# A change to a kernel

A Trainium2 kernel in raw Bass. Each change is traced through the code before it is run; then its result is given, and at the end why.

## The inputs

From the reference program:

~~~python
D_MODEL = 1024
BATCH = 1
SEQ = 256
DEPTH = 2
N_A_LAYERS = DEPTH // 2
N_B_LAYERS = DEPTH - N_A_LAYERS
N_DENSE = (DEPTH + 1) // 2
N_MOE = DEPTH // 2
CONV_K = 31
N_HEADS = 16
HEAD_DIM = D_MODEL // N_HEADS
MOBA_BLOCK = 256
MOBA_TOPK = 3
Q_CHUNK = 32
D_FF = ((8 * D_MODEL // 3 + 255) // 256) * 256
N_EXPERTS = 8
TOP_K_EXPERTS = 2
D_FF_EXPERT = 7 * D_MODEL // 2
ALPHA = (2.0 * DEPTH) ** 0.25
BETA = (8.0 * DEPTH) ** -0.25
LN_EPS = 1e-5
NEG_INF = -1e30
ADA_INIT = 0.5
DEPTH_2 = 1
CHUNK = 64
N_PREV_CHUNKS = 8
BAND = (N_PREV_CHUNKS + 1) * CHUNK
HEAD_DIM_2 = 64
N_HEADS_ATTN = 8
N_HEADS_RWKV = 8
D_ATTN = N_HEADS_ATTN * HEAD_DIM_2
D_RWKV = N_HEADS_RWKV * HEAD_DIM_2
REL_CLIP = 128
DECAY_LORA = 64
AAA_LORA = 64
MV_LORA = 32
GATE_LORA = 160
N_GROUPS = 4
EXPERTS_PER_GROUP = 8
N_EXPERTS_2 = N_GROUPS * EXPERTS_PER_GROUP
TOP_K_IN_GROUP = 2
D_EXPERT = 256
D_PLE = 256
DEEPNORM_ALPHA = (2 * DEPTH_2) ** 0.25
DEEPNORM_BETA = (8 * DEPTH_2) ** -0.25
Q0 = 0
def setup_inputs(seed=0):
    out = dict(first_inputs(seed))
    for name, value in second_inputs(seed + 1).items():
        if name != "x":
            out[name + "_2"] = value
    return out
def setup_inputs(seed=0):
    import zlib
    import numpy as np
    out = dict(_drawn_inputs(seed))
    spreads = {}
    factors = {'ada_b': 3.056,
     'conv_in_b': 4.486,
     'conv_dw_b': 4.397,
     'conv_norm_b': 5.362,
     'conv_out_b': 3.159,
     'kv_ada_b': 4.901,
     'router_b': 2.863,
     'rel_bias_2': 36.92,
     'decay_up_2': 7.658,
     'aaa_base_2': 6.919,
     'k_k_2': 54.183,
     'k_a_2': 8.0,
     'r_k_2': 3.43,
     'gn_g_2': 29.677,
     'gn_b_2': 38.956,
     'router_grp_bias_2': 8.0,
     'router_exp_bias_2': 21.713,
     'w_branch_attn_2': 2.682}
    for name, (base, spread) in spreads.items():
        noise = np.random.default_rng([zlib.crc32(name.encode()), seed]).standard_normal(out[name].shape)
        drawn = base * np.exp(spread * noise) if base else spread * noise
        out[name] = jnp.asarray(drawn.astype(out[name].dtype))
    for name, factor in factors.items():
        out[name] = (out[name] * factor).astype(out[name].dtype)
    return out
~~~

## The kernel

This version passes the check below. Parts that the changes do not touch are left out, as marked.

~~~python
import math
from contextlib import ExitStack
import concourse.bass as bass
from concourse import mybir
F32 = mybir.dt.float32
F32R = mybir.dt.float32r
I32 = mybir.dt.int32
ALU = mybir.AluOpType
ACT = mybir.ActivationFunctionType
AX = mybir.AxisListType.X
P = 128
UNIT = 2048
PE_BLOCKS = 3
SLOTS = 128
RAW, SPLIT = 6, 3
# ... lines 16 to 25 left out
            self.sems[name] = self.ctx.enter_context(self.nc.semaphore(name.replace(" ", "_")))
        return self.sems[name]
    def mark(self, label, sem, value):
        self.marks[label] = (sem, value)
    def at(self, label):
        if label not in self.marks and not self.known:
            return self.sem("stored"), 1
        sem, value = self.marks.get(label) or self.known[label]
        return self.sem(sem), value
class Engine:
    def __init__(self, tally, eng, name):
        self.t, self.eng, self.name = tally, eng, name
        self.stage = "start"
        self.last = None
    def tick(self, label=None):
        name = f"{self.name} {self.stage}"
        self.t.count[name] = self.t.count.get(name, 0) + 1
        self.last = (name, self.t.count[name])
        if label:
            self.t.mark(label, *self.last)
        return self.t.sem(name)
    def own(self):
        return self.t.sem(self.last[0]), self.last[1]
# ... lines 49 to 52 left out
        self.per = together * f // 512
# ... lines 54 to 61 left out
    at, n = {}, 0
# ... lines 63 to 68 left out
        at[name] = n
        n += rows
    return at, n
def block_pair(nc, A, out, known):
    D, S = 1024, A["x"].shape[1]
    KT, TT = D // P, S // P
    DEPTH = A["ada_w"].shape[0]
    ALPHA = (2.0 * DEPTH) ** 0.25
    HEADS, HEADS2, DA = 16, 8, 512
# ... lines 78 to 87 left out
    def add(key, w, c0, cols=256, kt=KT, split=True, r0=0):
        src = w[r0:r0 + kt * P, c0:c0 + cols].rearrange("(k p) n -> p k n", p=P)
        units.append((key, split, kt, cols, src))
# ... lines 91 to 106 left out
    late = [("ada", 1, j) for j in range(8)]
    def down(j):
        add(("ffn2", j), w2, 0, D, 2, r0=256 * j)
        for _ in range(3):
            if late:
                key = late.pop(0)
# ... lines 113 to 133 left out
    for n in range(m1.N):
        e, c = divmod(n, m1.per)
        for h in range(2):
            for what, c0 in ((0, 512 * c), (2, m1.f + 512 * c)):
                src = w13[e, 512 * h:512 * h + 512, c0:c0 + 512].rearrange("(k p) n -> p k n", p=P)
                moe_src[m1.first + m1.unit(n, what + h)] = [src[:, 2 * i:2 * i + 2, :] for i in range(2)]
            src = w2[e, 512 * c + 256 * h:512 * c + 256 * h + 256, :].rearrange("(k p) n -> p k n", p=P)
# ... lines 141 to 166 left out
    for n in range(m2.N):
        for h in range(2):
# ... lines 169 to 172 left out
            src = A["exp_down_2"][0][2 * n + h].rearrange("(k p) n -> p k n", p=P)
            moe_src[m2.first + m2.unit(n, 4 + h)] = [src[:, i:i + 1, :] for i in range(2)]
    for j in range(4):
        add(("pg", j), A["ple_gate_2"][0], 256 * j)
    add(("pp", 0), A["ple_proj_2"][0], 0, D, 2)
    at_unit = {u[0]: n for n, u in enumerate(units)}
    split_before = [0]
    for u in units:
        split_before.append(split_before[-1] + u[1])
    with ExitStack() as ctx:
# ... lines 183 to 188 stand in the diff
        bank = [ctx.enter_context(nc.psum_tensor(f"bank{i}", [P, 512], F32)) for i in range(8)]
        xT = sb("xT", [P, KT, S])
        arena = nc.sbuf_base
        Hh, Hl = sb("Hh", [P, KT, S], F32R), sb("Hl", [P, KT, S], F32R)
        g_at = nc.sbuf_base
        Gh, Gl = sb("Gh", [P, KT, S], F32R), sb("Gl", [P, KT, S], F32R)
        GhF = nc.alloc_sbuf_tensor_at("GhF", [P, KT, S], F32, offset=g_at)
        GlF = nc.alloc_sbuf_tensor_at("GlF", [P, KT, S], F32, offset=g_at + 4 * KT * S)
        tA, tB, tD, scr, tC = (sb(n, [P, KT, S]) for n in ("tA", "tB", "tD", "scr", "tC"))
        xg_hi = nc.alloc_sbuf_tensor_at("xg_hi", [P, 8, KT, P], F32R, offset=arena)
        xg_lo = nc.alloc_sbuf_tensor_at("xg_lo", [P, 8, KT, P], F32R, offset=arena + 4 * 8 * KT * P)
        cols = sb("cols", [P, KT, NROW])
        mods = sb("mods", [P, NV, KT])
        uT_at = nc.sbuf_base
        uT = sb("uT", [P, KT, PAD + S])
        psel = nc.alloc_sbuf_tensor_at("psel", [P, TT, 8 * P], F32R, offset=uT_at)
        gb = sb("gb", [P, KT])
        ident = sb("ident", [P, P])
        means = sb("means", [P, P])
# ... lines 208 to 213 stand in the diff
        fold = sb("fold", [P, len(FOLDS), 2, KT])
        alibi = sb("alibi", [P, 3 * P])
        pr = sb("pr", [P, 3, 3 * P])
# ... lines 217 to 219 left out
        before = sb("before", [P, P])
        slots = sb("slots", [P, 8 * P])
        part = sb("part", [P, 1])
        lower = sb("lower", [P, 8, 8])
        EM, GM = 32, 4
        pselT_at = nc.sbuf_base
# ... lines 226 to 231 stand in the diff
        RT = pr[:, :, :].rearrange("p a b -> p (a b)")[:, 0:12 * TT * EM].rearrange("p (r a e) -> p r a e", r=12, a=TT)
        m_iu = sb("m_iu", [P, P])[:, :]
        eLC = sb("eLC", [P, 4, 4])
# ... lines 235 to 237 left out
        mask = sb("mask", [P, 9, GM])
# ... lines 239 to 241 left out
        raw_landed = [ctx.enter_context(nc.semaphore(f"raw_landed{i}")) for i in range(RAW)]
        for i in range(RAW):
# ... lines 244 to 246 left out
        def weights(n):
            key, split, kt, c, _ = units[n]
            if split:
                s = split_before[n] % SPLIT
                return view(ring_hi, s, kt, c), view(ring_lo, s, kt, c)
# ... lines 252 to 258 stand in the diff
            b = GROUPS[group][i % len(GROUPS[group])]
            if T.occupant.get(b):
                pe.eng.wait_ge(*T.at("ev " + T.occupant[b]))
            T.occupant[b] = job
            T.banks[job] = b
            return bank[b]
        def ps(job):
            return bank[T.known.get("bank", {}).get(job, 0)]
# ... lines 267 to 280 left out
        flat = lambda t: t[:, :, :].rearrange("p a b -> p (a b)")
        uF = flat(uT)
        rel = prT[0:HEADS2, 0, :]
        du, gu1, gu2 = (flat(scr)[:, 512 * i:512 * i + 512] for i in range(3))
# ... lines 285 to 287 left out
        prF, prTF, sF, gF = flat(pr), flat(prT), flat(scr), flat(GhF)
        m_su, m_sl16, m_d16 = (alibi[:, P * i:P * i + P] for i in range(3))
        m_o32, m_o64, m_d64 = prF[:, 1024:1152], prTF[:, 1024:1152], uF[:, 2048:2176]
        four = lambda t: t.rearrange("p (i n) -> p i n", i=4)
        bc4 = lambda m: m.unsqueeze(1).to_broadcast([P, 4, P])
# ... lines 293 to 305 stand in the diff
        hid = [flat(tC)[:, 1024 + 512 * i:1536 + 512 * i] for i in range(2)]
        p_in = uF[:, 0:512].rearrange("p (a d) -> p a d", a=TT)
        cpad = scr[:, 0, :].rearrange("p (k m) -> p k m", k=KT)
        pairs = [(0, p) for p in range(12)] + [(2, p) for p in range(4)] + [(1, p) for p in range(12)]
        at_pair = {p: n for n, p in enumerate(pairs)}
# ... lines 311 to 314 left out
        def split_hi(act, upto):
            while nxt["act"] <= min(upto, len(units) - 1):
# ... lines 317 to 320 left out
                key, split, kt, c, _ = units[n]
# ... lines 322 to 327 left out
                nc.scalar.activation(ring_hi[:, i % SPLIT, 0:kt * c], ring_raw[:, n % RAW, 0:kt * c],
                                     ACT.Copy).then_inc(T.sem("hi_done"), 1)
        def split_lo(dve, upto):
            while nxt["dve"] <= min(upto, len(units) - 1):
# ... lines 332 to 335 left out
                key, split, kt, c, _ = units[n]
# ... lines 337 to 348 left out
        def attention(pe, name, heads, Q, K, V, between=None):
            mm = nc.tensor.matmul
            bank_o = {}
            for i in range(heads + 3):
                if i < heads:
# ... lines 354 to 359 left out
                    mm(b[:, P:3 * P], Q[r, k, P:S], K[r, k, :], start=True, stop=True).then_inc(pe.tick(f"mm {name} s {h}"), 1)
# ... lines 361 to 370 left out
                if i >= 3:
                    h = i - 3
                    k, r = h // 2, slice(64 * (h % 2), 64 * (h % 2) + 64)
                    if h % 2 == 0:
                        bank_o[k] = take(pe, f"{name} o {k}", "C")
# ... lines 376 to 378 left out
                    hs = slice(64 * h, 64 * h + 64)
                    mm(b[r, 0:S], V[:, 0, hs], prT[:, h % 3, 0:2 * P], start=True, stop=False,
                       skip_group_check=True)
                    mm(b[r, P:S], V[:, 1, hs], prT[:, h % 3, 2 * P:3 * P], start=False, stop=True,
                               skip_group_check=True).then_inc(pe.tick(f"mm {name} o {h}"), 1)
# ... lines 384 to 391 stand in the diff
            def each(n, one):
                def body(b):
                    for i in range(n):
                        last = one(b, i)
                    return last
                return body
            pe.eng.wait_ge(*T.at("lora landed"))
            for j in range(2):
# ... lines 400 to 404 left out
                def gate(b, i):
                    mm(b[:, i * S:(i + 1) * S], blk(gu1, i), tB[:, 5, :], start=True, stop=False)
                    return mm(b[:, i * S:(i + 1) * S], blk(gu2, i), tB[:, 6, :], start=False, stop=True)
                job(f"gg {j}", each(2, gate), ["sigmoid g"])
            pe.eng.wait_ge(*T.at("chunk masks"))
            for a in range(TT):
                job(f"vtok {a}", each(4, lambda b, i: nc.tensor.transpose(
                    b[:, i * P:(i + 1) * P], tB[:, i, a * P:(a + 1) * P], ident[:, :])), ["mix 7"])
            for name, tile, w in (("ss", lambda k: tC[:, k, :], "k squared"), ("rk", lambda k: tC[:, k, :], "r k")):
                for j in range(2):
# ... lines 415 to 499 stand in the diff
                                                                   tile(2 * j + i), start=True, stop=True)), [w])
        def rwkv_act(act):
# ... lines 502 to 504 left out
            run(tB[0:64, 7, :], tB[0:64, 4, :], ACT.Tanh).then_inc(act.tick("tanh w"), 1)
            run(tB[:, 5:7, :], tB[:, 5:7, :], ACT.Sigmoid).then_inc(act.tick("sigmoid g"), 1)
            for j in range(2):
# ... lines 508 to 516 left out
                run(gg[:, 2 * j:2 * j + 2, :], ps(f"gg {j}")[:, :].rearrange("p (k t) -> p k t", k=2),
                             ACT.Copy).then_inc(act.tick(f"ev gg {j}"), 1)
            T.mark("w a g", *act.last)
            for a in range(TT):
                act.eng.wait_ge(*T.at(f"mm vtok {a}"))
                run(Vtok[:, a, :], ps(f"vtok {a}")[:, :], ACT.Copy).then_inc(act.tick(f"ev vtok {a}"), 1)
# ... lines 523 to 530 left out
            run(GhF[:, 0:4, :], four(uF[:, 0:1024]), ACT.Exp).then_inc(act.tick(), 1)
            run(GhF[:, 4:8, :], four(uF[:, 0:1024]), ACT.Exp, scale=-1.0).then_inc(act.tick(), 1)
            run(four(uF[:, 1024:2048]), four(uF[:, 1024:2048]), ACT.Exp).then_inc(act.tick(), 1)
            ends = GhF[:, 0:4, :].rearrange("p k (c t) -> p k c t", t=64)[:, :, :, 63]
# ... lines 535 to 578 stand in the diff
                act.eng.wait_ge(*T.at(f"mm gv {j}"))
                run(GhF[:, 4 + 2 * j:6 + 2 * j, :], ps(f"gv {j}")[:, :].rearrange("p (k t) -> p k t", k=2),
# ... lines 581 to 583 left out
            run(Gh[:, 0:4, :], yT, ACT.Copy).then_inc(act.tick("Gh wb"), 1)
        def rwkv_dve(dve):
# ... lines 586 to 597 left out
            for k in range(4):
                for c in range(4):
                    cs = slice(64 * c, 64 * c + 64)
                    nc.vector.tensor_tensor_scan(uF[:, 256 * k + 64 * c:256 * k + 64 * c + 64],
                                                          ones[:, 0:64], tC[:, k, cs], 0.0, ALU.mult, ALU.add).then_inc(dve.tick(), 1)
# ... lines 603 to 628 left out
            tt(rt_, rt_, GhF[:, 0:4, :], ALU.mult).then_inc(dve.tick(), 1)
            tt(kt_, kt_, GhF[:, 4:8, :], ALU.mult).then_inc(dve.tick(), 1)
            tt(bt_, bt_, GhF[:, 4:8, :], ALU.mult).then_inc(dve.tick(), 1)
            stt(at_.rearrange("p k t -> p (k t)"), at_.rearrange("p k t -> p (k t)"), -1.0,
                         uF[:, 1024:2048], ALU.mult, ALU.mult).then_inc(dve.tick(), 1)
            T.mark("decayed", *dve.last)
            for j in range(2):
                s = slice(2 * j, 2 * j + 2)
                dve.eng.wait_ge(*T.at(f"mm rk {j}"))
# ... lines 638 to 698 stand in the diff
                dve.eng.wait_ge(*T.at("mm gm 1"))
                stt(o, ps(f"gm {j}")[:, :], -1.0 / 64, o, ALU.mult, ALU.add).then_inc(dve.tick(f"ev gm {j}"), 1)
# ... lines 701 to 704 left out
            tt(yT, yT, GhF[:, 4:8, :], ALU.mult).then_inc(dve.tick(), 1)
            dve.eng.wait_ge(*dve.own())
            for k in range(4):
                ts(yT[:, k, :], yT[:, k, :], col("gn_g_2", k), col("gn_b_2", k), ALU.mult, ALU.add).then_inc(dve.tick(), 1)
            dve.eng.wait_ge(*dve.own())
            tt(yT, yT, bonus, ALU.add).then_inc(dve.tick(), 1)
            dve.eng.wait_ge(*dve.own())
            tt(yT, yT, gg, ALU.mult).then_inc(dve.tick("y out"), 1)
            dve.eng.wait_ge(*T.at("Gh wb"))
            tt(Gh[:, 4:8, :], yT, Gh[:, 0:4, :].bitcast(F32), ALU.subtract).then_inc(dve.tick("Gl wb"), 1)
# ... lines 715 to 739 left out
        def moe_pe(pe, m, H):
            mm, eng, nm = nc.tensor.matmul, pe.eng, m.name
            U, SB = m.first, split_before[m.first]
            tok = [ring[:, (SB + 2) % SPLIT, :].rearrange("p (a d) -> p a d", a=TT) for ring in (ring_hi, ring_lo)]
# ... lines 744 to 903 left out
        def moe_act(act, m):
            run, eng, nm = nc.scalar.activation, act.eng, m.name
            U, SB = m.first, split_before[m.first]
# ... lines 907 to 985 left out
        def moe_dve(dve, m):
            tt, ts, stt = nc.vector.tensor_tensor, nc.vector.tensor_scalar, nc.vector.scalar_tensor_tensor
            eng, nm, E = dve.eng, m.name, m.E
            U, SB = m.first, split_before[m.first]
# ... lines 990 to 1275 left out
        tiles = lambda t, n: [t[:, P * i:P * i + P] for i in range(n)]
# ... lines 1277 to 1317 left out
        def softmax_exp(act, name, heads, dst, between=None):
# ... lines 1319 to 1380 left out
        def _(eng):
# ... lines 1382 to 1388 left out
            flat = lambda ap: ap
# ... lines 1390 to 1438 left out
            def spread():
                sp.eng.wait_ge(*T.at("m1 done"))
                sp.eng.wait_ge(*T.at("rel ready"))
                for h in range(HEADS2):
                    row = rel[h:h + 1, :]
                    src = bass.AP(row.tensor, row.offset + P - 1, [list(row.ap[0]), [-1, P], [1, S]])
                    small_load("bias landed", relb[:, h, :], src)
            def lora():
                sp.eng.wait_ge(*T.at("z ln3 7"))
# ... lines 1448 to 1450 left out
                sp.eng.wait_ge(*T.at("gu2 cleared"))
                small_load("lora landed", gu2[96:P, :], A["gate_up_2"][0, P:P + 32, :])
            for n, (key, split, kt, c, src) in enumerate(units):
# ... lines 1454 to 1461 left out
                if key == ("rw", 7):
                    lora()
                if key == ("gb", 0):
                    sp.eng.wait_ge(*T.at("m1 done"))
                    small_load("m2 router landed", rw[:, :, 0:32], A["router_exp_2"][0].rearrange("(k p) n -> p k n", p=P))
                    small_load("m2 router landed", rw[:, :, 32:36], A["router_grp_2"][0].rearrange("(k p) n -> p k n", p=P))
                    small_load("m2 router landed", rbias[:, 0:32], A["router_exp_bias_2"].to_broadcast([P, 32]))
                    small_load("m2 router landed", rbias[:, 32:36], A["router_grp_bias_2"].to_broadcast([P, 4]))
# ... lines 1470 to 1475 stand in the diff
                        sp.eng.wait_ge(T.sem("hi_done"), split_before[m] + 1)
                        sp.eng.wait_ge(T.sem("lo_done"), split_before[m] + 1)
                    else:
                        sp.eng.wait_ge(T.sem("unit_done"), m + 1)
                if src is None:
                    for h in range(2):
                        part = moe_src[n][h]
                        dst = ring_raw[:, n % RAW, 1024 * h:1024 * h + 1024]
                        if len(part.shape) == 3:
                            dst = dst.rearrange("p (k n) -> p k n", k=part.shape[1])
                        eng.dma_start(dst, part).then_inc(raw_landed[n % RAW], 16)
                    continue
                dst = view(ring_raw, n % RAW, kt, c)
                half = kt // 2
                for h in range(2):
                    eng.dma_start(dst[:, h * half:(h + 1) * half, :], src[:, h * half:(h + 1) * half, :])\
                       .then_inc(raw_landed[n % RAW], 16)
            y = tB[:, :, :].rearrange("p (a k) t -> p a (k t)", a=TT)
            for a in range(TT):
                sp.eng.wait_ge(*T.at(f"out {a}"))
# ... lines 1496 to 1498 left out
        def _(eng):
# ... lines 1500 to 2348 left out
        A = {name: nc.dram_tensor(f"in_{name}", arrays[f"in_{name}"].shape,
                                  _mybir.dt.from_np(arrays[f"in_{name}"].dtype), kind="ExternalInput").ap()
             for name in _INS}
        out = nc.dram_tensor("out_0", inputs["x"].shape, _mybir.dt.float32, kind="ExternalOutput").ap()
        return nc, block_pair(nc, A, out, known)
    _, known = program({})
    nc, _ = program(known)
    r = _run(nc, [arrays], core_ids=[0])
    return r.results[0]["out_0"]
~~~

## The check

Each version is built for the chip and then run in the instruction-level simulator with its race detector on. The run must end, and the outputs must be finite and agree with the reference within bounds. A version can fail by a data race, a semaphore race, a deadlock, NaN or inf, wrong values, a read of memory that it has not written, or a refusal by the build. The simulator fills memory that was never written with NaN and refuses most reads of bytes that still belong to an earlier tile.

## Change 1, to the kernel above

~~~diff
--- before.py
+++ after.py
@@ -183,6 +183,7 @@
         T = Tally(nc, ctx, known)
         def sb(name, shape, dt=F32):
             return ctx.enter_context(nc.sbuf_tensor(name, shape, dt))
+        raw_at = -(-nc.sbuf_base // 32) * 32
         ring_raw = sb("ring_raw", [P, RAW, UNIT])
         ring_hi = sb("ring_hi", [P, SPLIT, UNIT], F32R)
         ring_lo = sb("ring_lo", [P, SPLIT, UNIT], F32R)
@@ -208,6 +209,7 @@
         mh_at = nc.sbuf_base
         mh = sb("mh", [P, 8, P], F32R)
         stat = nc.alloc_sbuf_tensor_at("stat", [P, 2, S], F32, offset=mh_at)
+        turn2 = nc.alloc_sbuf_tensor_at("turn2", [P, 512], F32, offset=mh_at + 2048)
         eps = sb("eps", [P, 2])
         warm = sb("warm", [P, 1])
         FOLDS = {"ffnin": (0, 0, 4, 3), "kv": (1, 2, 1, 0), "q": (1, 1, 1, 0), "m1": (2, 1, 4, 3)}
@@ -226,6 +228,11 @@
         pselT = sb("pselT", [P, 8, S], F32R)
         convd = nc.alloc_sbuf_tensor_at("convd", [P, KT, S], F32, offset=pselT_at)
         relb = nc.alloc_sbuf_tensor_at("relb", [P, HEADS2, S], F32, offset=pselT_at)
+        held = {k: raw_at + 4 * UNIT * (at_unit[("w_out", k)] % RAW) for k in range(2)}
+        XA2 = nc.alloc_sbuf_tensor_at("XA2", [P, HEADS2, P], F32, offset=held[0])
+        ZV2 = nc.alloc_sbuf_tensor_at("ZV2", [P, 512], F32, offset=held[0] + 4096)
+        ArbT2 = nc.alloc_sbuf_tensor_at("ArbT2", [P, HEADS2, P], F32, offset=held[1])
+        ArkT2 = nc.alloc_sbuf_tensor_at("ArkT2", [P, HEADS2, P], F32, offset=held[1] + 4096)
         first_slot = {m.name: sb(f"first_slot_{m.name}", [P, m.E]) for m in (m1, m2)}
         rw = sb("rw", [P, KT, EM + GM])
         rbias = sb("rbias", [P, EM + GM])
@@ -252,7 +259,8 @@
             return view(ring_raw, n % RAW, kt, c), None
         def landed(e, n):
             e.eng.wait_ge(T.sem(f"raw_landed {n % RAW}"), 32 * (n // RAW + 1))
-        GROUPS = {"A": [0, 1, 2, 3], "B": [4, 5], "C": [6, 7], "D": [4, 5, 6, 7]}
+        GROUPS = {"A": [0, 1, 2, 3], "B": [4, 5], "C": [6, 7], "D": [4, 5, 6, 7],
+                  "q0": [0, 1, 2], "q1": [3, 4, 5], "state": [7], "y": [6]}
         def take(pe, job, group="A"):
             i = T.rot.get(group, 0)
             T.rot[group] = i + 1
@@ -293,13 +301,18 @@
         rt_, kt_, bt_, at_ = tA[:, 0:4, :], tA[:, 4:8, :], tC[:, 4:8, :], tD[:, 0:4, :]
         bonus, gg = tC[:, 0:4, :], tD[:, 4:8, :]
         Vtok = tB[:, 4:8, :].rearrange("p (a k) t -> p a (k t)", a=TT)
-        XA = flat(tB)[:, 0:1024].rearrange("p (h t) -> p h t", h=HEADS2)
-        ArbT = uF[:, 0:1024].rearrange("p (h t) -> p h t", h=HEADS2)
-        ArkT = uF[:, 1024:2048].rearrange("p (h t) -> p h t", h=HEADS2)
-        mS, mAt, mSt = (prF[:, 0:512], prTF[:, 0:512]), prF[:, 512:1024], prTF[:, 512:1024]
-        mT = stat[:, :, :].rearrange("p a b -> p (a b)")
-        ktok, btok, ZV, Pm = (gF[:, 512 * i:512 * i + 512] for i in range(4))
-        U, Sbd = sF[:, 0:512], sF[:, 512:1024]
+        by_h = lambda t: t.rearrange("p (h t) -> p h t", h=HEADS2)
+        ktok, btok, ZV1, Pm = (gF[:, 512 * i:512 * i + 512] for i in range(4))
+        XA = by_h(flat(tB)[:, 0:1024]), XA2[:, :, :]
+        ArbT = by_h(uF[:, 0:1024]), ArbT2[:, :, :]
+        ArkT = by_h(uF[:, 1024:2048]), ArkT2[:, :, :]
+        ZV = ZV1, ZV2[:, :]
+        rF = flat(relb)
+        mS = (prF[:, 0:512], prTF[:, 0:512]), (rF[:, 0:512], rF[:, 512:1024])
+        mAt = prF[:, 512:1024], rF[:, 1024:1536]
+        mSt = prTF[:, 512:1024], rF[:, 1536:2048]
+        mT = stat[:, :, :].rearrange("p a b -> p (a b)"), turn2[:, :]
+        U, Sc = sF[:, 0:512], sF[:, 512:768].rearrange("p (i v) -> p i v", i=4)
         yT = scr[:, 4:8, :]
         mh_hi, mh_lo = mh[:, 0:4, :], mh[:, 4:8, :]
         gate_act = [flat(tC)[:, 512 * i:512 * i + 512] for i in range(2)]
@@ -384,8 +397,8 @@
         def rwkv_pe(pe):
             mm = nc.tensor.matmul
             pe.stage = "rwkv"
-            def job(name, body, waits=()):
-                b = take(pe, name)
+            def job(name, body, waits=(), group="A"):
+                b = take(pe, name, group)
                 for label in waits:
                     pe.eng.wait_ge(*T.at(label))
                 body(b).then_inc(pe.tick("mm " + name), 1)
@@ -415,85 +428,182 @@
                     job(f"{name} {j}", each(2, lambda b, i: mm(b[:, i * S:(i + 1) * S], m_d64,
                                                                    tile(2 * j + i), start=True, stop=True)), [w])
             pe.eng.wait_ge(*T.at("decayed"))
-            for a in range(TT):
+            f4 = lambda t: (lambda i: t[:, i * P:(i + 1) * P])
+            def prod(l, rr):
+                return each(4, lambda b, i: mm(b[:, i * P:(i + 1) * P], l(i), rr(i), start=True, stop=True))
+            def tok(a):
                 cs = slice(a * P, (a + 1) * P)
-                for name, src in (("ktok", kt_), ("btok", bt_)):
+                for q, (name, src) in enumerate((("ktok", kt_), ("btok", bt_))):
                     job(f"{name} {a}", each(4, lambda b, i: nc.tensor.transpose(
-                        b[:, i * P:(i + 1) * P], src[:, i, cs], ident[:, :])))
+                        b[:, i * P:(i + 1) * P], src[:, i, cs], ident[:, :])), group=f"q{q}")
+            def outer(a, q, name, l, rr):
+                r, cs = slice(64 * q, 64 * q + 64), slice(a * P, (a + 1) * P)
+                job(f"{name} {a} {q}", each(4, lambda b, i: mm(b[:, i * P:(i + 1) * P], l[r, i, cs], rr[r, i, cs],
+                                                               start=True, stop=True)), group=f"q{q}")
+            def strict(a, q):
+                outer(a, q, "At", bt_, at_)
+                outer(a, q, "A", at_, bt_)
+                outer(a, q, "Mak", kt_, at_)
+            def squares(a, q):
+                n = f"{a} {q}"
+                pe.eng.wait_ge(*T.at(f"TX {n} 0"))
+                job(f"S2 {n} 0", prod(f4(mSt[q]), f4(mS[q][0])), group=f"q{q}")
+                job(f"S2t {n} 0", prod(f4(mS[q][0]), f4(mSt[q])), group=f"q{q}")
+            def zv(a, q):
+                n = f"{a} {q}"
+                pe.eng.wait_ge(*T.at(f"Mak {n}"))
+                pe.eng.wait_ge(*T.at("Vtok"))
+                job(f"ZV {n}", each(4, lambda b, i: mm(
+                    b[:, i * 64:i * 64 + 64], mS[q][1][:, i * P:(i + 1) * P],
+                    Vtok[:, a, 128 * i + 64 * q:128 * i + 64 * q + 64], start=True, stop=True)), group=f"q{q}")
+            def reads(a, q):
+                outer(a, q, "Arb", bt_, rt_)
+                outer(a, q, "Ark", kt_, rt_)
+            def level(a, q, lev):
+                n = f"{a} {q}"
+                pe.eng.wait_ge(*T.at(f"S2 {n} {lev}"))
+                power = mS[q][(lev + 1) % 2]
+                if lev < 2:
+                    job(f"S2 {n} {lev + 1}", prod(f4(mSt[q]), f4(power)), group=f"q{q}")
+                if lev < 1:
+                    job(f"S2t {n} {lev + 1}", prod(f4(power), f4(mSt[q])), group=f"q{q}")
+                pe.eng.wait_ge(*T.at(f"TX {n} {lev}"))
+                job(f"XS {n} {lev}", prod(f4(power), lambda i: XA[a][:, 2 * i + q, :]), group=f"q{q}")
+            def turn_x(a, q, o):
+                n = f"{a} {q}"
+                pe.eng.wait_ge(*T.at(f"TX {n} {3 + o}"))
+                job(f"TR {n} {o}", each(4, lambda b, i: nc.tensor.transpose(
+                    b[:, i * P:(i + 1) * P], XA[a][:, 2 * i + q, :], ident[:, :])), group=f"q{q}")
+            def joined(a, q, o):
+                n = f"{a} {q}"
+                pe.eng.wait_ge(*T.at(f"off {n} {o}"))
+                pe.eng.wait_ge(*T.at(f"ev TR {n} {o}"))
+                job(f"Q {n} {o}", prod(f4(mSt[q]), f4(mT[q])), group=f"q{q}")
+            def joined_x(a, q, o):
+                n = f"{a} {q}"
+                pe.eng.wait_ge(*T.at(f"ev Q {n} {o}"))
+                job(f"XQ {n} {o}", prod(f4(mS[q][0]), lambda i: XA[a][:, 2 * i + q, :]), group=f"q{q}")
+            by_chunk = lambda c: (slice(64 * (c % 2), 64 * (c % 2) + 64), slice(64 * c, 64 * c + 64))
+            of_head = lambda h: (slice(64 * (h % 2), 64 * (h % 2) + 64), h // 2, slice(64 * h, 64 * h + 64))
+            def state_p(c):
+                b0, t64 = by_chunk(c)
+                pe.eng.wait_ge(*T.at(f"S {c}"))
+                b = [take(pe, f"P {c} {q}", f"q{q}") for q in range(2)]
+                for h in range(HEADS2):
+                    r, i, _ = of_head(h)
+                    last = mm(b[h % 2][b0, 64 * i:64 * i + 64], at_[r, i, t64], Sc[r, i, :], start=True, stop=True)
+                    if h >= HEADS2 - 2:
+                        last.then_inc(pe.tick(f"mm P {c} {h % 2}"), 1)
+            def state_u(c):
+                b0, _ = by_chunk(c)
+                a = c // 2
+                if c % 2 == 0:
+                    for q in range(2):
+                        pe.eng.wait_ge(*T.at(f"TX {a} {q} 5"))
+                        pe.eng.wait_ge(*T.at(f"ev ZV {a} {q}"))
+                if c:
+                    pe.eng.wait_ge(*T.at(f"P {c}"))
+                src = Pm if c else ZV[0]
+                job(f"U {c}", each(8, lambda b, h: mm(b[b0, 64 * h:64 * h + 64], XA[a][b0, h, b0],
+                                                      src[b0, 64 * h:64 * h + 64], start=True, stop=True)), group="state")
+            def state_s(c):
+                b0, _ = by_chunk(c)
+                a = c // 2
+                pe.eng.wait_ge(*T.at(f"U {c}"))
+                pe.eng.wait_ge(*T.at(f"tok {a}"))
+                def body(b, h):
+                    r, i, hs = of_head(h)
+                    o = b[r, 64 * i:64 * i + 64]
+                    mm(o, ktok[b0, hs], Vtok[b0, a, hs], start=True, stop=False, skip_group_check=True)
+                    return mm(o, btok[b0, hs], U[b0, hs], start=False, stop=True, skip_group_check=True)
+                job(f"S {c}", each(8, body), group="state")
+            def out_block(a, h):
+                return ps_y[a][64 * (h % 2):64 * (h % 2) + 64, (h // 2) * P:(h // 2 + 1) * P]
+            ps_y = {}
+            def y_v(a):
+                ps_y[a] = take(pe, f"ys {a}", "y")
                 for q in range(2):
-                    r = slice(64 * q, 64 * q + 64)
-                    n = f"{a} {q}"
-                    def outer(l, rr):
-                        return each(4, lambda b, i: mm(b[:, i * P:(i + 1) * P], l[r, i, cs], rr[r, i, cs],
-                                                       start=True, stop=True))
-                    job(f"A {n}", outer(at_, bt_))
-                    job(f"At {n}", outer(bt_, at_))
-                    job(f"Mak {n}", outer(kt_, at_))
-                    X = lambda i: XA[:, 2 * i + q, :]
-                    def prod(l, rr):
-                        return each(4, lambda b, i: mm(b[:, i * P:(i + 1) * P], l(i), rr(i), start=True, stop=True))
-                    f4 = lambda t: (lambda i: t[:, i * P:(i + 1) * P])
-                    pe.eng.wait_ge(*T.at(f"TX {n} 0"))
-                    job(f"S2 {n} 0", prod(f4(mSt), f4(mS[0])))
-                    job(f"S2t {n} 0", prod(f4(mS[0]), f4(mSt)))
-                    pe.eng.wait_ge(*T.at(f"Mak {n}"))
-                    pe.eng.wait_ge(*T.at("Vtok"))
-                    job(f"ZV {n}", each(4, lambda b, i: mm(
-                        b[:, i * 64:i * 64 + 64], mS[1][:, i * P:(i + 1) * P],
-                        Vtok[:, a, 128 * i + 64 * q:128 * i + 64 * q + 64], start=True, stop=True)))
-                    job(f"Arb {n}", outer(bt_, rt_))
-                    job(f"Ark {n}", outer(kt_, rt_))
-                    for lev in range(3):
-                        pe.eng.wait_ge(*T.at(f"S2 {n} {lev}"))
-                        power = mS[(lev + 1) % 2]
-                        if lev < 2:
-                            job(f"S2 {n} {lev + 1}", prod(f4(mSt), f4(power)))
-                        if lev < 1:
-                            job(f"S2t {n} {lev + 1}", prod(f4(power), f4(mSt)))
-                        pe.eng.wait_ge(*T.at(f"TX {n} {lev}"))
-                        job(f"XS {n} {lev}", prod(f4(power), X))
-                    for o in range(2):
-                        pe.eng.wait_ge(*T.at(f"TX {n} {3 + o}"))
-                        job(f"TR {n} {o}", each(4, lambda b, i: nc.tensor.transpose(
-                            b[:, i * P:(i + 1) * P], X(i), ident[:, :])))
-                        pe.eng.wait_ge(*T.at(f"off {n} {o}"))
-                        pe.eng.wait_ge(*T.at(f"ev TR {n} {o}"))
-                        job(f"Q {n} {o}", prod(f4(mSt), f4(mT)))
-                        pe.eng.wait_ge(*T.at(f"ev Q {n} {o}"))
-                        job(f"XQ {n} {o}", prod(f4(mS[0]), X))
-                    pe.eng.wait_ge(*T.at(f"TX {n} 5"))
-                ys = take(pe, f"ys {a}", "C")
-                for cc in range(2):
-                    c = 2 * a + cc
-                    b0 = slice(64 * cc, 64 * cc + 64)
-                    t64 = slice(a * P + 64 * cc, a * P + 64 * cc + 64)
-                    pe.eng.wait_ge(*T.at(f"S {c}"))
-                    job(f"P {c}", each(4, lambda b, i: mm(b[b0, i * P:(i + 1) * P], at_[:, i, t64],
-                                                              Sbd[:, i * P:(i + 1) * P], start=True, stop=True)))
-                    for i in range(4):
-                        last = mm(ys[:, i * P + 64 * cc:i * P + 64 * cc + 64], Sbd[:, i * P:(i + 1) * P],
-                                  rt_[:, i, t64], start=True, stop=True)
-                    last.then_inc(pe.tick(f"mm ys {a}"), 1)
-                    pe.eng.wait_ge(*T.at(f"P {c}"))
-                    job(f"U {c}", each(8, lambda b, h: mm(b[b0, 64 * h:64 * h + 64], XA[b0, h, b0],
-                                                              Pm[b0, 64 * h:64 * h + 64], start=True, stop=True)))
-                    pe.eng.wait_ge(*T.at(f"U {c}"))
-                    pe.eng.wait_ge(*T.at(f"tok {a}"))
-                    def state(b, i):
-                        ks = slice(i * P, (i + 1) * P)
-                        mm(b[:, ks], ktok[b0, ks], Vtok[b0, a, ks], start=True, stop=False)
-                        return mm(b[:, ks], btok[b0, ks], U[b0, ks], start=False, stop=True)
-                    if c < 3:
-                        job(f"S {c}", each(4, state))
-                yu = take(pe, f"yu {a}", "B")
-                pe.eng.wait_ge(*T.at(f"Ark {a} 1"))
-                pe.eng.wait_ge(*T.at(f"Arb {a} 1"))
+                    pe.eng.wait_ge(*T.at(f"Ark {a} {q}"))
                 for h in range(HEADS2):
-                    o = yu[64 * (h % 2):64 * (h % 2) + 64, (h // 2) * P:(h // 2 + 1) * P]
-                    hs = slice(64 * h, 64 * h + 64)
-                    mm(o, U[:, hs], ArbT[:, h, :], start=True, stop=False, skip_group_check=True)
-                    last = mm(o, Vtok[:, a, hs], ArkT[:, h, :], start=False, stop=True, skip_group_check=True)
+                    mm(out_block(a, h), Vtok[:, a, 64 * h:64 * h + 64], ArkT[a][:, h, :], start=h < 2, stop=False,
+                       skip_group_check=True)
+            def y_s(c):
+                _, t64 = by_chunk(c)
+                a = c // 2
+                pe.eng.wait_ge(*T.at(f"S {c}"))
+                for h in range(HEADS2):
+                    r, i, _ = of_head(h)
+                    o = ps_y[a][r, i * P + 64 * (c % 2):i * P + 64 * (c % 2) + 64]
+                    mm(o, Sc[r, i, :], rt_[r, i, t64], start=False, stop=False,
+                       skip_group_check=True).then_inc(pe.tick(f"mm ys {c}"), 1)
+            def y_u(a):
+                for q in range(2):
+                    pe.eng.wait_ge(*T.at(f"Arb {a} {q}"))
+                pe.eng.wait_ge(*T.at(f"U {2 * a + 1}"))
+                for h in range(HEADS2):
+                    last = mm(out_block(a, h), U[:, 64 * h:64 * h + 64], ArbT[a][:, h, :], start=False, stop=True,
+                              skip_group_check=True)
                 last.then_inc(pe.tick(f"mm yu {a}"), 1)
+            tok(0)
+            strict(0, 0)
+            strict(0, 1)
+            squares(0, 0)
+            zv(0, 0)
+            squares(0, 1)
+            zv(0, 1)
+            reads(0, 0)
+            reads(0, 1)
+            for lev in range(3):
+                level(0, 0, lev)
+                level(0, 1, lev)
+            for o in range(2):
+                for step in (turn_x, joined, joined_x):
+                    step(0, 0, o)
+                    step(0, 1, o)
+            strict(1, 0)
+            state_u(0)
+            strict(1, 1)
+            squares(1, 0)
+            zv(1, 0)
+            state_s(0)
+            squares(1, 1)
+            zv(1, 1)
+            reads(1, 0)
+            state_p(1)
+            reads(1, 1)
+            level(1, 0, 0)
+            state_u(1)
+            level(1, 1, 0)
+            level(1, 0, 1)
+            state_s(1)
+            level(1, 1, 1)
+            level(1, 0, 2)
+            level(1, 1, 2)
+            y_v(0)
+            y_s(1)
+            turn_x(1, 0, 0)
+            turn_x(1, 1, 0)
+            y_u(0)
+            joined(1, 0, 0)
+            joined(1, 1, 0)
+            tok(1)
+            joined_x(1, 0, 0)
+            joined_x(1, 1, 0)
+            state_p(2)
+            turn_x(1, 0, 1)
+            turn_x(1, 1, 1)
+            y_v(1)
+            joined(1, 0, 1)
+            joined(1, 1, 1)
+            y_s(2)
+            joined_x(1, 0, 1)
+            joined_x(1, 1, 1)
+            state_u(2)
+            state_s(2)
+            state_p(3)
+            y_s(3)
+            state_u(3)
+            y_u(1)
             for name, tile, w in (("gm", lambda k: yT[:, k, :], "y 1"), ("gv", lambda k: GhF[:, k, :], "y squared")):
                 for j in range(2):
                     job(f"{name} {j}", each(2, lambda b, i: mm(b[:, i * S:(i + 1) * S], m_d64,
@@ -535,44 +645,71 @@
             act.eng.wait_ge(*act.own())
             run(eLC[:, :, :], ends, ACT.Copy).then_inc(act.tick("exps"), 1)
             act.eng.wait_ge(*T.at("decayed"))
-            for a in range(TT):
+            def tok(a):
                 for name, dst in (("ktok", ktok), ("btok", btok)):
                     act.eng.wait_ge(*T.at(f"mm {name} {a}"))
                     if a:
                         act.eng.wait_ge(*T.at("mm S 1"))
-                        act.eng.wait_ge(*T.at(f"mm ys {0}"))
                     run(dst, ps(f"{name} {a}")[:, :], ACT.Copy).then_inc(act.tick(f"ev {name} {a}"), 1)
                 T.mark(f"tok {a}", *act.last)
+            def zv(a, q):
+                n = f"{a} {q}"
+                act.eng.wait_ge(*T.at(f"mm ZV {n}"))
+                dst = ZV[a].rearrange("p (i q v) -> p i q v", i=4, q=2)[:, :, q, :]
+                run(dst, ps(f"ZV {n}")[:, 0:256].rearrange("p (i v) -> p i v", i=4), ACT.Copy)\
+                    .then_inc(act.tick(f"ev ZV {n}"), 1)
+            def square(a, q, lev):
+                n = f"{a} {q}"
+                act.eng.wait_ge(*T.at(f"mm S2 {n} {lev}"))
+                run(mS[q][(lev + 1) % 2], ps(f"S2 {n} {lev}")[:, :], ACT.Copy)\
+                    .then_inc(act.tick(f"ev S2 {n} {lev}"), 1)
+                if lev < 2:
+                    act.eng.wait_ge(*T.at(f"mm S2t {n} {lev}"))
+                    run(mSt[q], ps(f"S2t {n} {lev}")[:, :], ACT.Copy).then_inc(act.tick(f"ev S2t {n} {lev}"), 1)
+                T.mark(f"S2 {n} {lev}", *act.last)
+            def turn_x(a, q, o):
+                n = f"{a} {q}"
+                act.eng.wait_ge(*T.at(f"mm TR {n} {o}"))
+                run(mT[q], ps(f"TR {n} {o}")[:, :], ACT.Copy).then_inc(act.tick(f"ev TR {n} {o}"), 1)
+            def joined(a, q, o):
+                n = f"{a} {q}"
+                act.eng.wait_ge(*T.at(f"mm Q {n} {o}"))
+                run(mS[q][0], ps(f"Q {n} {o}")[:, :], ACT.Copy).then_inc(act.tick(f"ev Q {n} {o}"), 1)
+            def state_u(c):
+                b0 = slice(64 * (c % 2), 64 * (c % 2) + 64)
+                act.eng.wait_ge(*T.at(f"mm U {c}"))
+                if c == 2:
+                    act.eng.wait_ge(*T.at("mm yu 0"))
+                run(U[b0, :], ps(f"U {c}")[b0, :], ACT.Copy).then_inc(act.tick(f"ev U {c}"), 1)
+                T.mark(f"U {c}", *act.last)
+            def y_out(a):
+                act.eng.wait_ge(*T.at(f"mm yu {a}"))
+                run(yT[:, :, a * P:(a + 1) * P], four(ps(f"ys {a}")[:, :]), ACT.Copy).then_inc(act.tick(f"ev ys {a}"), 1)
+                T.mark(f"y {a}", *act.last)
+            tok(0)
+            for a in range(TT):
+                if a:
+                    state_u(0)
                 for q in range(2):
-                    n = f"{a} {q}"
-                    act.eng.wait_ge(*T.at(f"mm ZV {n}"))
-                    zv = ZV.rearrange("p (i q v) -> p i q v", i=4, q=2)[:, :, q, :]
-                    if a and q == 0:
-                        act.eng.wait_ge(*T.at("P 1"))
-                    run(zv, ps(f"ZV {n}")[:, 0:256].rearrange("p (i v) -> p i v", i=4), ACT.Copy).then_inc(act.tick(f"ev ZV {n}"), 1)
-                    for lev in range(3):
-                        last = f"S2t {n} {lev}" if lev < 2 else f"S2 {n} {lev}"
-                        act.eng.wait_ge(*T.at("mm " + last))
-                        run(mS[(lev + 1) % 2], ps(f"S2 {n} {lev}")[:, :], ACT.Copy)\
-                            .then_inc(act.tick(f"ev S2 {n} {lev}"), 1)
-                        if lev < 2:
-                            run(mSt, ps(f"S2t {n} {lev}")[:, :], ACT.Copy).then_inc(act.tick(f"ev S2t {n} {lev}"), 1)
-                        T.mark(f"S2 {n} {lev}", *act.last)
-                    for o in range(2):
-                        act.eng.wait_ge(*T.at(f"mm TR {n} {o}"))
-                        run(mT, ps(f"TR {n} {o}")[:, :], ACT.Copy).then_inc(act.tick(f"ev TR {n} {o}"), 1)
-                        act.eng.wait_ge(*T.at(f"mm Q {n} {o}"))
-                        run(mS[0], ps(f"Q {n} {o}")[:, :], ACT.Copy).then_inc(act.tick(f"ev Q {n} {o}"), 1)
-                for cc in range(2):
-                    c = 2 * a + cc
-                    b0 = slice(64 * cc, 64 * cc + 64)
-                    act.eng.wait_ge(*T.at(f"mm U {c}"))
-                    if a:
-                        act.eng.wait_ge(*T.at("mm yu 0"))
-                    run(U[b0, :], ps(f"U {c}")[b0, :], ACT.Copy).then_inc(act.tick(f"ev U {c}"), 1)
-                    T.mark(f"U {c}", *act.last)
-                act.eng.wait_ge(*T.at(f"mm ys {a}"))
-                run(yT[:, :, a * P:(a + 1) * P], four(ps(f"ys {a}")[:, :]), ACT.Copy).then_inc(act.tick(f"ev ys {a}"), 1)
+                    zv(a, q)
+                    square(a, q, 0)
+                square(a, 0, 1)
+                if a:
+                    state_u(1)
+                square(a, 1, 1)
+                square(a, 0, 2)
+                square(a, 1, 2)
+                for o in range(2):
+                    turn_x(a, 0, o)
+                    turn_x(a, 1, o)
+                    joined(a, 0, o)
+                    joined(a, 1, o)
+                    if a and o == 0:
+                        tok(1)
+                        y_out(0)
+            state_u(2)
+            state_u(3)
+            y_out(1)
             act.eng.wait_ge(*T.at("y centred"))
             run(GhF[:, 0:4, :], yT, ACT.Square).then_inc(act.tick("y squared"), 1)
             for j in range(2):
@@ -638,61 +775,75 @@
                 dve.eng.wait_ge(*T.at("mm rk 1"))
                 tt(tC[:, s, :], tB[:, s, :], ps(f"rk {j}")[:, :].rearrange("p (k t) -> p k t", k=2),
                             ALU.mult).then_inc(dve.tick(f"ev rk {j}"), 1)
-            nc.vector.memset(Sbd, 0.0).then_inc(dve.tick("S 0"), 1)
+            nc.vector.memset(Sc, 0.0).then_inc(dve.tick("S 0"), 1)
             dve.eng.wait_ge(*T.at("chunk masks"))
             dve.eng.wait_ge(*T.at("ev vtok 1"))
+            by_head = lambda t, q: t.rearrange("p (i q) t -> p i q t", q=2)[:, :, q, :]
+            def masked(a, q, job, dst, mask):
+                n = f"{job} {a} {q}"
+                dve.eng.wait_ge(*T.at("mm " + n))
+                tt(dst, four(ps(n)[:, :]), bc4(mask), ALU.mult).then_inc(dve.tick("ev " + n), 1)
+                T.mark(n, *dve.last)
+            def strict(a, q):
+                masked(a, q, "At", four(mAt[q]), m_su)
+                dve.eng.wait_ge(*dve.own())
+                tt(four(mSt[q]), four(mAt[q]), bc4(m_d16), ALU.mult).then_inc(dve.tick(), 1)
+                masked(a, q, "A", four(mS[q][0]), m_sl16)
+                dve.eng.wait_ge(*dve.own())
+                tt(by_head(XA[a], q), four(mSt[q]), bc4(ident[:, :]), ALU.add).then_inc(dve.tick(f"TX {a} {q} 0"), 1)
+                masked(a, q, "Mak", four(mS[q][1]), m_su)
+            def reads(a, q):
+                masked(a, q, "Arb", by_head(ArbT[a], q), m_iu)
+                masked(a, q, "Ark", by_head(ArkT[a], q), m_iu)
+            def add(a, q, job, mark):
+                x = by_head(XA[a], q)
+                dve.eng.wait_ge(*T.at("mm " + job))
+                tt(x, x, four(ps(job)[:, :]), ALU.add).then_inc(dve.tick("ev " + job), 1)
+                T.mark(f"TX {a} {q} {mark}", *dve.last)
+            def off(a, q, o):
+                tt(four(mSt[q]), four(mAt[q]), bc4((m_o32, m_o64)[o]), ALU.mult).then_inc(dve.tick(f"off {a} {q} {o}"), 1)
+            def state_p(c):
+                b0 = slice(64 * (c % 2), 64 * (c % 2) + 64)
+                for q in range(2):
+                    dve.eng.wait_ge(*T.at(f"mm P {c} {q}"))
+                    dve.eng.wait_ge(*T.at(f"ev ZV {c // 2} {q}"))
+                    part = lambda t: t.rearrange("p (i q v) -> p i q v", i=4, q=2)[b0, :, q, :]
+                    tt(part(Pm), four(ps(f"P {c} {q}")[b0, 0:256]), part(ZV[c // 2]), ALU.add)                        .then_inc(dve.tick(f"ev P {c} {q}"), 1)
+                T.mark(f"P {c}", *dve.last)
+            def state_s(c):
+                dve.eng.wait_ge(*T.at(f"mm S {c}"))
+                if c:
+                    dve.eng.wait_ge(*T.at(f"mm ys {c}"))
+                tt(Sc, Sc, four(ps(f"S {c}")[:, 0:256]), ALU.add).then_inc(dve.tick(f"ev S {c}"), 1)
+                dve.eng.wait_ge(*dve.own())
+                tt(Sc, Sc, eLC[:, :, c].unsqueeze(2).to_broadcast([P, 4, 64]),
+                            ALU.mult).then_inc(dve.tick(f"S {c + 1}"), 1)
             for a in range(TT):
+                strict(a, 0)
+                strict(a, 1)
+                if a:
+                    state_s(0)
+                reads(a, 0)
+                if a:
+                    state_p(1)
+                reads(a, 1)
+                for lev in range(2):
+                    add(a, 0, f"XS {a} 0 {lev}", lev + 1)
+                    add(a, 1, f"XS {a} 1 {lev}", lev + 1)
                 for q in range(2):
-                    n = f"{a} {q}"
-                    def masked(job, dst, mask, waits=()):
-                        dve.eng.wait_ge(*T.at("mm " + job))
-                        for label in waits:
-                            dve.eng.wait_ge(*T.at(label))
-                        tt(dst, four(ps(job)[:, :]), bc4(mask), ALU.mult).then_inc(dve.tick("ev " + job), 1)
-                        T.mark(job, *dve.last)
-                    by_head = lambda t: t.rearrange("p (i q) t -> p i q t", q=2)[:, :, q, :]
-                    masked(f"A {n}", four(mS[0]), m_sl16)
-                    masked(f"At {n}", four(mAt), m_su)
-                    masked(f"Mak {n}", four(mS[1]), m_su)
-                    dve.eng.wait_ge(*T.at(f"At {n}"))
-                    tt(four(mSt), four(mAt), bc4(m_d16), ALU.mult).then_inc(dve.tick(), 1)
-                    dve.eng.wait_ge(*dve.own())
-                    if a:
-                        dve.eng.wait_ge(*T.at("mm U 1"))
-                    tt(by_head(XA), four(mSt), bc4(ident[:, :]), ALU.add).then_inc(dve.tick(f"TX {n} 0"), 1)
-                    late = ["mm yu 0"] if a else []
-                    masked(f"Arb {n}", by_head(ArbT), m_iu, late)
-                    masked(f"Ark {n}", by_head(ArkT), m_iu)
-                    def add(job):
-                        dve.eng.wait_ge(*T.at("mm " + job))
-                        tt(by_head(XA), by_head(XA), four(ps(job)[:, :]), ALU.add).then_inc(dve.tick("ev " + job), 1)
-                    for lev in range(3):
-                        add(f"XS {n} {lev}")
-                        T.mark(f"TX {n} {lev + 1}", *dve.last)
-                    for o, mk in enumerate((m_o32, m_o64)):
-                        tt(four(mSt), four(mAt), bc4(mk), ALU.mult).then_inc(dve.tick(f"off {n} {o}"), 1)
-                        add(f"XQ {n} {o}")
-                        T.mark(f"TX {n} {4 + o}", *dve.last)
-                for cc in range(2):
-                    c = 2 * a + cc
-                    b0 = slice(64 * cc, 64 * cc + 64)
-                    dve.eng.wait_ge(*T.at(f"mm P {c}"))
-                    dve.eng.wait_ge(*T.at(f"ev ZV {a} 1"))
-                    tt(Pm[b0, :], ps(f"P {c}")[b0, :], ZV[b0, :], ALU.add).then_inc(dve.tick(f"ev P {c}"), 1)
-                    T.mark(f"P {c}", *dve.last)
-                    if c < 3:
-                        dve.eng.wait_ge(*T.at(f"mm S {c}"))
-                        tt(Sbd, Sbd, ps(f"S {c}")[:, :], ALU.add).then_inc(dve.tick(f"ev S {c}"), 1)
-                        dve.eng.wait_ge(*dve.own())
-                        tt(four(Sbd), four(Sbd), bc4(m_d64), ALU.mult).then_inc(dve.tick(), 1)
-                        dve.eng.wait_ge(*dve.own())
-                        tt(four(Sbd), four(Sbd), eLC[:, :, c].unsqueeze(2).to_broadcast([P, 4, P]),
-                                    ALU.mult).then_inc(dve.tick(f"S {c + 1}"), 1)
-                dve.eng.wait_ge(*T.at(f"ev ys {a}"))
-                dve.eng.wait_ge(*T.at(f"mm yu {a}"))
-                o = yT[:, :, a * P:(a + 1) * P]
-                tt(o, o, four(ps(f"yu {a}")[:, :]), ALU.add).then_inc(dve.tick(f"ev yu {a}"), 1)
-                T.mark(f"y {a}", *dve.last)
+                    add(a, q, f"XS {a} {q} 2", 3)
+                    off(a, q, 0)
+                if a:
+                    state_s(1)
+                for o in range(2):
+                    for q in range(2):
+                        add(a, q, f"XQ {a} {q} {o}", 4 + o)
+                        if o == 0:
+                            off(a, q, 1)
+                    if a and o == 0:
+                        state_p(2)
+            state_s(2)
+            state_p(3)
             for j in range(2):
                 o = yT[:, 2 * j:2 * j + 2, :].rearrange("p k t -> p (k t)")
                 dve.eng.wait_ge(*T.at(f"mm gm {j}"))
@@ -1470,6 +1621,8 @@
                 if key == ("pg", 0):
                     sp.eng.wait_ge(*T.at("m2 psel read"))
                     small_load("p landed", p_in, A["p_2"][0, 0].rearrange("(a p) d -> p a d", p=P))
+                if key == ("w_out", 0):
+                    sp.eng.wait_ge(*T.at("mm yu 1"))
                 if n >= RAW:
                     m = n - RAW
                     if units[m][1]:
~~~

### Trace

1. Hunks, in order.
 - Setup: `raw_at` is the 32-byte-rounded base of `ring_raw`. `turn2` is 2048 B at `mh_at + 2048`. `XA2`, `ZV2`, `ArbT2` and `ArkT2` lie in the raw-ring slots of units `("w_out", 0)` and `("w_out", 1)`.
 - `GROUPS` gains q0=[0,1,2], q1=[3,4,5], state=[7], y=[6].
 - Views: XA, ArbT, ArkT and ZV become pairs by `a`; mS, mAt, mSt and mT become pairs by `q`, the second of the first three in `relb`. The [P,512] `Sbd` becomes `Sc` [P,4,64].
 - PE, ACT and DVE: the loops are replaced by interleaved steps. Y accumulates in one bank, and P 0 and ys 0 are dropped.
 - Sync: a wait for "mm yu 1" before unit `w_out 0`.

2. Sizes. A ring slot is 4*2048 = 8192 B. XA2 is 8*128*4 = 4096 B and ZV2 is 2048 B after it: 6144 B. ArbT2 and ArkT2 are 4096 B each: 8192 B exactly. `mh` is 8*128*4 = 4096 B, so `stat` (2048 B) and `turn2` (2048 B) fill it. `rF` has 8*256 = 2048 columns, and its four 512-column views fit. SBUF does not grow.

3. Labels. `T.at` fails on an unknown label in the second build. "mm P c q", "ev P c q" and "P c" exist for c=1..3. "S 1" to "S 3" come from `tick(f"S {c + 1}")`, c=0..2. "mm ys 1" to "mm ys 3" are ticked eight times each, and the mark keeps the last. "y 1" is now marked by ACT in `y_out`. "TX a q 5" comes from `4 + o`. Every occupant has an "ev": ys through `ev ys {a}`, U and S through ACT and DVE. All resolve.

4. PSUM bits in bank 6. `y_v` has `start=h < 2`. h=0 writes partitions 0-63 and clears the bank's bits on quadrants 0,1; h=1 does quadrants 2,3. h=2..7 find clear bits and overwrite. By the Trainium skill's PSUM page, `first_mm` clears a bank by written quadrants, and a later matmul adds where bits are set. All 512 columns are written, so `y_s` and `y_u` with start=False add. Bank 7 in `state_s`: each start=True is followed at once by its accumulating partner on the same columns, so the next head's clear harms no sum still open.

5. Row tiles. `outer` and `state_p` read rows `r`; q=0 goes to banks 0-2 and q=1 to 3-5, so two row tiles never share a bank there. `y_s` puts both row tiles in bank 6, but rows 0-63 write partitions 0-63 and rows 64-127 write 64-127. Is that a conflict? The skill's PSUM page gives the measured error for one bank × quadrant; these are different quadrants, though its quoted rule is stricter. A residual doubt only.

6. Algebra. `state_p`: lhsT `at_[r, i, t64]`, output tokens in `b0`, rhs `Sc[r, i, :]`. `state_s`: lhsT `ktok[b0, hs]` gives key rows in `r`, values in 64*i; `Sc` matches. The decay broadcasts `eLC[:, :, c]` over 64. With S=0 at c=0, U 0 = XA·ZV, and the source is `ZV[0]`. y of chunk 0 has no state term. The order (S + sum)*decay is kept.

7. Deadlock, pass a=0. q0 rotation: ktok b0, At b1, A b2, Mak b0, S2 b1, S2t b2, ZV b0, Arb b1 (needs ev S2), Ark b2 (needs ev S2t). ACT runs `zv`, `square` for q=0 first, and ZV 0 0 is already issued. Level 0 takes b0, b1, b2 after ev ZV, ev Arb, ev Ark; DVE's `reads` follow both `strict`s, whose matmuls are issued. After level 2 come TR b0, Q b1, XQ b2, twice: 21 jobs, so a=1 starts again on b0.

8. Deadlock, a=1. U 0: ACT's first item. S 0: DVE serves it after `strict(1, 1)`, and PE issued both stricts before. P 1 takes q0 b2 (ev ZV 1 0) and q1 b0 or later in rotation: q1 At b0, A b1, Mak b2, S2 b0, S2t b1, ZV b2, P b0 (ev S2 1 1 0); the two evictions in parentheses are served by ACT before it blocks. ACT `square(1, 0, 1)` precedes `state_u(1)`, and its matmuls are in `level(1, 0, 0)`, before U 1. DVE `state_s(1)` needs mm S 1 and mm ys 1, both before `turn_x(1, 0, 0)` on PE. `tok(1)` on ACT needs mm S 1. P 2 needs S 2, reached before DVE's XQ adds. `y_v(1)` needs ev ys 0, after mm yu 0. U 2, S 2, P 3, ys 3, U 3 then run straight. No cycle.

9. Removed waits. The "mm U 1" before XA and "mm yu 0" before Arb fall with separate buffers. "mm ys 0" before tok protected nothing in ktok; "mm S 1" stays. U rows 0-63 are rewritten at c=2 after "mm yu 0". Pm rows 64-127 at c=3 follow mm P 3, which PE issues after U 1. `Sc`: mm P is waited in `state_p` before the matching `state_s`, and "mm ys" inside it.

10. mS reuse. ACT writes `mS[q][1]` after mm ZV (the `zv` call precedes `square(a, q, 0)`). At lev 1 it writes `mS[q][0]` after S2 1, past the readers S2 0 and S2t 0. At lev 2 it writes `mS[q][1]` after S2 2, which PE issues after XS 0. `mSt` is rewritten by `off` only after mm XS 2 or mm XQ 0. PE completes matmuls in program order. For a=1 DVE writes mAt and mSt after mm At 1 q, issued after XQ 0 q 1. DVE's own reads of mSt sit behind `dve.own()`, whose later count covers the earlier tick.

11. Borrowed memory. Who last used the ring slots? Units w_out−6 and −5; the unit order is in lines left out. The next writer is held by the new "mm yu 1" wait, and w_out 1 follows if the order is natural. Would a split of w_out or a small load queued behind it be needed before yu 1? rwkv's printed core has no split call; the rest is left out. `relb` must be dead after attention and loaded before rwkv; m_o32 and m_o64 inside pr and prT imply attention is not running then, but which side it stands on is not printed. `turn2` over mh_lo has the same lifetime as mT over stat as far as printed.

12. Operands. The DVE adds have one PSUM input each, ACT outputs are fp32, and `four(ps[b0, 0:256])` matches `part(...)` as [64,4,64]. Legal.

13. Weighing. No printed line fails. The riskiest access is DVE's first write of XA2 in a raw slot, closed on the far side by `sp.eng.wait_ge(*T.at("mm yu 1"))`; the near side and `relb` rest on left-out lines. The forecast is that it will pass, with a deadlock or race over the borrowed buffers as what remains.

Verdict before the run: it passes the check (chance of passing: 72 in 100).

### Result

The version passed the check. It also gave the right result on a Trainium2 chip.

## Why change 1 passed

A near version failed with a data race:

~~~text
PsumBankConflict: PSUM bank conflict (core 0): PE WRITE(bank7) and the earlier PE WRITE(bank7) both use PSUM bank 7, partitions 64-95, and nothing orders them: the earlier instruction is PE instruction #9603 and engine PE is only synchronized with PE instructions through #9582. PSUM collision: two Tensor Engine matmuls from different row tiles (stationary operands at SBUF partitions 0 and 64, tiling mode 64x64) write the same PSUM bank quadrant (partitions 64-127 and 64-127) without ordering. The PE array runs different row tiles of one tiling mode concurrently; on trn2 this is NRT error 1004 (PSUM_COLLISION) at 4 or more fp32 columns per matmul and silently wrong sums at 1-2 columns.
[cut]
~~~

From that version to this one:

~~~diff
--- before.py
+++ after.py
@@ -489,8 +489,10 @@
                 b0, t64 = by_chunk(c)
                 pe.eng.wait_ge(*T.at(f"S {c}"))
-                def body(b, h):
-                    r, i, hs = of_head(h)
-                    return mm(b[b0, hs], at_[r, i, t64], Sc[r, i, :], start=True, stop=True)
-                job(f"P {c}", each(8, body), group="state")
+                b = [take(pe, f"P {c} {q}", f"q{q}") for q in range(2)]
+                for h in range(HEADS2):
+                    r, i, _ = of_head(h)
+                    last = mm(b[h % 2][b0, 64 * i:64 * i + 64], at_[r, i, t64], Sc[r, i, :], start=True, stop=True)
+                    if h >= HEADS2 - 2:
+                        last.then_inc(pe.tick(f"mm P {c} {h % 2}"), 1)
             def state_u(c):
                 b0, _ = by_chunk(c)
@@ -524,5 +526,5 @@
                     pe.eng.wait_ge(*T.at(f"Ark {a} {q}"))
                 for h in range(HEADS2):
-                    mm(out_block(a, h), Vtok[:, a, 64 * h:64 * h + 64], ArkT[a][:, h, :], start=True, stop=False,
+                    mm(out_block(a, h), Vtok[:, a, 64 * h:64 * h + 64], ArkT[a][:, h, :], start=h < 2, stop=False,
                        skip_group_check=True)
             def y_s(c):
@@ -803,8 +805,9 @@
             def state_p(c):
                 b0 = slice(64 * (c % 2), 64 * (c % 2) + 64)
-                dve.eng.wait_ge(*T.at(f"mm P {c}"))
                 for q in range(2):
+                    dve.eng.wait_ge(*T.at(f"mm P {c} {q}"))
                     dve.eng.wait_ge(*T.at(f"ev ZV {c // 2} {q}"))
-                tt(Pm[b0, :], ps(f"P {c}")[b0, :], ZV[c // 2][b0, :], ALU.add).then_inc(dve.tick(f"ev P {c}"), 1)
+                    part = lambda t: t.rearrange("p (i q v) -> p i q v", i=4, q=2)[b0, :, q, :]
+                    tt(part(Pm), four(ps(f"P {c} {q}")[b0, 0:256]), part(ZV[c // 2]), ALU.add)                        .then_inc(dve.tick(f"ev P {c} {q}"), 1)
                 T.mark(f"P {c}", *dve.last)
             def state_s(c):
~~~

`state_p` is the likeliest place to break. Each head reads its stationary operand `at_[r, i, t64]` from partitions 0-63 or 64-127 by `h % 2`, while every head writes the same output partitions `b0`. Two row tiles therefore aim at the same quadrants.

The line that keeps them apart is `b = [take(pe, f"P {c} {q}", f"q{q}") for q in range(2)]` with `b[h % 2]`. Even heads go to a bank of [0, 1, 2], odd heads to a bank of [3, 4, 5]. DVE then waits for `mm P {c} {q}` per half.

The near version used `b[b0, hs]` in one job of `group="state"`, which is bank 7. Its message names that bank, stationary operands at partitions 0 and 64, and output partitions 64-127 for both. That fits an odd chunk, likely `P 1`, the first P job. The message does not print the job name.

The rule is in the message and on the Trainium skill's PSUM page: matmuls of different row tiles of one tiling mode that write one bank quadrant must be ordered. Program order on PE is not enough. `state_s` and `state_u` may stay in bank 7, since their row tile is `b0` for all heads of a chunk, and `take` waits for the previous occupant's eviction.

The trace in hindsight. The forecast was right. Step 5 decided it: q=0 and q=1 go to banks 0-2 and 3-5. It did not examine bank 7, where the contraction rows of `state_u` and `state_s` are `b0` throughout; the code closes that.



Recounted: 21 jobs per group in pass a=0, and 24 in pass a=1, which adds P 1, P 2 and P 3; P 1 falls on the third bank of q0 and the first of q1.

The result settles step 5's doubt about `y_s` for this kernel: two row tiles in bank 6 on different quadrants passed the check, and the chip result was right. Step 11 rested on left-out lines for the borrowed ring slots and `relb`; the check found no race there. Step 4's `start=h < 2` holds; the run shown does not test the values with `start=True` on all heads (not run).

To carry over. When per-head matmuls with a 64-row contraction are packed into a shared PSUM bank, list for each the start partition of the stationary operand and the output quadrants; different row tiles of one tiling mode on one bank quadrant need separate banks or quadrants, or a wait or an explicit drain between them.
